# A change to a kernel

A Trainium2 kernel in raw Bass. Each change is traced through the code before it is run; then its result is given, and at the end why.

## The inputs

From the reference program:

~~~python
D_MODEL = 1024
BATCH = 1
SEQ = 256
DEPTH = 2
GRID_W = 64
CTX_LEN = 256
N_MIXERS = 4
Q_BLOCK = 128
ROPE_THETA = 10000.0
NORM_EPS = 1e-6
CONV_WIDTH = 31
CONV_PAD = CONV_WIDTH // 2
GQA_HEADS = 16
GQA_KV_HEADS = 4
GQA_GROUP = GQA_HEADS // GQA_KV_HEADS
GQA_HEAD_DIM = D_MODEL // GQA_HEADS
POOL_WINDOWS = (2, 4, 8, 16)
POOL_GROUP = D_MODEL // len(POOL_WINDOWS)
MLA_HEADS = 16
MLA_NOPE = 64
MLA_ROPE = 32
MLA_V = 64
MLA_QK = MLA_NOPE + MLA_ROPE
MLA_Q_LORA = 768
MLA_KV_LORA = 256
D_FF = 4 * D_MODEL
N_CONV = (DEPTH + 3) // N_MIXERS
N_GQA = (DEPTH + 2) // N_MIXERS
N_POOL = (DEPTH + 1) // N_MIXERS
N_MLA = DEPTH // N_MIXERS
MEM_LEN = 256
EPS = 1e-6
N_NORMS = 8
D_FF_2 = 2816
RW_HEADS = 8
RW_HEAD_DIM = 64
RW_WIDTH = RW_HEADS * RW_HEAD_DIM
RW_DECAY_RANK = 64
RW_AAA_RANK = 64
RW_GATE_RANK = 128
RW_LN_EPS = 64e-5
RW_SIZES = (RW_WIDTH, RW_WIDTH, RW_WIDTH, RW_DECAY_RANK, RW_AAA_RANK, RW_GATE_RANK)
RT_HEADS = 4
RT_KEY_DIM = 128
RT_VAL_DIM = 128
def setup_inputs(seed=0):
    out = dict(first_inputs(seed))
    for name, value in second_inputs(seed + 1).items():
        if name != "x":
            out[name + "_2"] = value
    return out
def setup_inputs(seed=0):
    import zlib
    import numpy as np
    out = dict(_drawn_inputs(seed))
    spreads = {}
    factors = {'conv_b_dw': 3.282,
     'conv_ln_b': 5.32,
     'gqa_q_norm': 8.0,
     'gqa_k_norm': 8.0,
     'rw_ln_g_2': 4.845,
     'rw_ln_b_2': 4.373,
     'rt_gn_g_2': 3.887,
     'rt_gn_b_2': 3.958,
     'dsa_q_norm_g_2': 6.167,
     'dsa_kv_norm_g_2': 8.0,
     'sc_conv_b_2': 48.675}
    for name, (base, spread) in spreads.items():
        noise = np.random.default_rng([zlib.crc32(name.encode()), seed]).standard_normal(out[name].shape)
        drawn = base * np.exp(spread * noise) if base else spread * noise
        out[name] = __import__('jax').numpy.asarray(drawn.astype(out[name].dtype))
    for name, factor in factors.items():
        out[name] = (out[name] * factor).astype(out[name].dtype)
    return out
~~~

## The kernel

This version passes the check below. Parts that the changes do not touch are left out, as marked.

~~~python
from contextlib import ExitStack, contextmanager
import numpy as np
import concourse.bass as bass
from concourse import mybir
F32 = mybir.dt.float32
F32R = mybir.dt.float32r
ACT = mybir.ActivationFunctionType
ALU = mybir.AluOpType
AX = mybir.AxisListType.X
P = 128
T = 256
D = 1024
KT = D // P
RING = 4
WHOLE = 3
HALVES = 3
# ... lines 17 to 25 left out
GROUP_PANELS = 2 * KT
# ... lines 27 to 51 left out
    at, n = {}, 0
    for name, width in table:
        at[name] = (n, width)
# ... lines 55 to 58 left out
def first_stream():
    mods, splits = "m" * GROUP_PANELS, "s" * (2 * KT)
# ... lines 61 to 66 left out
SPLIT_AT = [n for n, kind in enumerate(FIRST) if kind == "s"]
# ... lines 68 to 131 left out
    split = iter(np.concatenate([np.stack([pw1[:KT], pw1[KT:]], 1).reshape(-1, P, D), k_panels(a["conv_w_pw2"][0])]))
# ... lines 133 to 199 left out
        self.key, self.eng, self.plan, self.n = key, eng, plan, 0
    def step(self, ins, name=None):
        self.n += 1
        if name is not None:
            self.plan[self.key, name] = self.n
    def base(self, name):
        self.plan[self.key, name] = self.n
# ... lines 207 to 212 left out
def build(nc, const, vec, xs, mem, weights, out, plan):
    with ExitStack() as ctx:
# ... lines 215 to 222 left out
        split = sb("HS2", 28 + 2 * KT * T + 4 * T + 108, dt=F32R)
# ... lines 224 to 227 left out
        X = sb("X", KT, 2 * T)
# ... lines 229 to 238 left out
        ps = ctx.enter_context(nc.psum_tensor("ps", [P, 8, 512], F32))
# ... lines 240 to 243 left out
        splits_used = sem("splits_used")
        x_restored = sem("x_restored")
        pe_done, act_done, dve_done, pool_done = (sem(f"{k}_done") for k in ("pe", "act", "dve", "pool"))
        sems = {"pe": pe_done, "act": act_done, "dve": dve_done, "pool": pool_done, "native": natives_done,
                "split": splits_used}
        def at(key, name):
            return plan.get((key, name), 1)
# ... lines 251 to 282 left out
        LAT = slice(T, 2 * T)
        ACC = lambda k: ps[:, 4 + k // 2, (k % 2) * T:(k % 2 + 1) * T]
# ... lines 285 to 325 left out
        XQ, XO, XG = area(2048, 4, T), area(3072, 4, T), area(4096, KT, T)
# ... lines 327 to 329 left out
        GSQ, GRR = area(9216, 2, 512), con[:, used_up:used_up + 1024].rearrange("p (q t) -> p q t", q=2)
# ... lines 331 to 346 left out
        CHUNKS = (slice(0, 64), slice(64, P))
# ... lines 348 to 358 left out
        SQD = area(18176, 3, T)
        lo_of = lambda h: 64 * (h % 2)
        GQA_PAIRS = [(j, t) for j in range(8) for t in range(2)]
        PR2, PT2 = area(13568, 3, 2, 512), area(16640, 2, 2, 512)
        MSQ = area(19456, KT, T)
        AS2 = AS.rearrange("p (n x) e -> p n x e", x=2)
        XA_UNITS = [(h, t, 2) for h in range(4) for t in range(2)]
        DSA_ORDER = [(2 * m + x, t) for m in range(4) for t in range(2) for x in range(2)]
# ... lines 367 to 372 stand in the diff
        @block.sync
        def _(sp):
            sp.dma_start(vecs[:, :], vec).then_inc(inputs_in[1], 16)
            sp.dma_start(con[:, 0:CON_HEAD], const[:, 0:CON_HEAD]).then_inc(inputs_in[0], 16)
            total = plan.get(("panel", "total"), RING)
            for n in range(total):
                if n >= RING:
                    native, split = freed(n - RING)
                    if native:
                        sp.wait_ge(natives_done, native)
# ... lines 383 to 390 left out
        def _(pe):
# ... lines 392 to 394 left out
            def panel(i=None, back=0):
                n = NATIVE_AT[natives[0]] if natives[0] < len(NATIVE_AT) else panels[0]
                panels[0] += 1
                natives[0] += 1
                slot, value = n % RING, 16 * (n // RING + 1)
                pe.wait_ge(full[slot], value if i is None else 16 * (TURN // RING) * i + value)
                return ring[:, slot, :]
            def used(ins, name=None):
                ins.then_inc(natives_done, 1)
                if name is not None:
                    plan["native", name] = natives[0]
# ... lines 406 to 408 left out
            def feature_tile(dst, rhs, w, per_k=None, first=True, name=None):
# ... lines 410 to 413 left out
                used(ins, name)
# ... lines 415 to 423 left out
            splits = [0]
            def split_panel(i=None):
                slot = splits[0] % HALVES
                panels[0] += 1
                splits[0] += 1
                pe.wait_ge(lowers_ready, splits[0] if i is None else splits[0] + i * TURN)
                return WS[:, slot, 0, :], WS[:, slot, 1, :]
            def three_products(dst, w, cut, upper, lower, first, last):
                pe.matmul(dst, w[0][:, cut], upper, start=first, stop=False, skip_group_check=True)
                pe.matmul(dst, w[0][:, cut], lower, start=False, stop=False, skip_group_check=True)
                return pe.matmul(dst, w[1][:, cut], upper, start=False, stop=last, skip_group_check=True)
            def first_two(dsts, starts, tag, halves=lambda half, k: HS2[:, half, k, :], sums=False):
                ws = split_panel(), split_panel()
                for k in range(KT):
                    cut = slice(k * P, (k + 1) * P)
# ... lines 439 to 442 left out
                for k in range(KT):
# ... lines 444 to 450 left out
                    for dst, w in zip(dsts, ws):
                        ins = pe.matmul(dst, w[0][:, k * P:(k + 1) * P], halves(1, k), start=False, stop=(k == KT - 1),
                                        skip_group_check=True)
                        if k == KT - 1:
                            ins.then_inc(splits_used, 1)
            def split_section(tag, size):
                plan["panel", tag], plan["split", tag] = panels[0], splits[0]
                sections.append((panels[0], size))
            def split_tile(dst, name, first=True, halves=lambda half, k: HS2[:, half, k, :], ready=None):
                w = split_panel()
                for k in range(KT):
                    if ready:
                        pe.wait_ge(*after(*ready(k)))
                    ins = three_products(dst, w, slice(k * P, (k + 1) * P), halves(0, k), halves(1, k),
                                         first and k == 0, k == KT - 1)
                ins.then_inc(splits_used, 1)
                plan["split", name] = splits[0]
            def hidden_loop(tag, tiles, kinds):
                per = kinds + 1
                split_section(tag, per * tiles)
# ... lines 471 to 473 left out
                def up(t, i=None):
# ... lines 475 to 477 left out
                    for q in range(kinds):
                        w = split_panel(i)
                        for k in range(KT):
                            ins = three_products(ps[:, t % 2, q * T:(q + 1) * T], w, slice(k * P, (k + 1) * P),
                                                 HS2[:, 0, k, :], HS2[:, 1, k, :], k == 0 and q == 0, k == KT - 1)
                        ins.then_inc(splits_used, 1)
                def down(t, i=None):
                    value = d0 + steps * t + steps
                    pe.wait_ge(dve_done, value if i is None else value + i * steps * body)
                    w = split_panel(i)
                    for k in range(KT):
                        ins = three_products(ACC(k), w, slice(k * P, (k + 1) * P), HTS[:, t % 2, 0, :],
                                             HTS[:, t % 2, 1, :], i is None and t == 0 and k % 2 == 0, t == tiles - 1)
                        if t == tiles - 1 and k in (1, 3, 5):
                            s.step(ins.then_inc(pe_done, 1), f"{tag}.acc{k // 2}")
                    ins.then_inc(splits_used, 1)
# ... lines 494 to 499 left out
                plan["split", tag + ".up1"] = splits[0]
# ... lines 501 to 506 left out
                turns(n, splits)
                for t in range(2 + n * body, tiles):
                    up(t)
                    plan["split", tag + ".last_up"] = splits[0]
                    down(t - 1)
                down(tiles - 1)
                plan["split", tag + ".last"] = splits[0]
            def mod_panel(g, q):
                k, right = q // 2, q % 2
                w = panel()
# ... lines 517 to 520 left out
                for x in range(2):
                    rows = slice(32 * (2 * right + x), 32 * (2 * right + x) + 32)
                    ins = pe.matmul(ps[rows, MOD_BANK[g], :], SCP[:, k, :], w[:, x * CHUNK:(x + 1) * CHUNK], start=(k == 0),
                                    stop=(k == KT - 1), skip_group_check=True)
                used(ins, f"mod{g}")
# ... lines 526 to 569 left out
            plan["panel", "pw1"], plan["split", "pw1"] = panels[0], splits[0]
            for j in range(KT):
# ... lines 572 to 575 left out
                if j == 0:
                    first_two((ps[:, 0, :], ps[:, 1, :]), (True, True), "pw1", conv_halves)
                    plan["split", "pw1_0_1"] = splits[0]
# ... lines 579 to 620 left out
            plan["panel", "pw2"], plan["split", "pw2"] = panels[0], splits[0]
            first_two((ps[:, 0, :], ps[:, 1, :]), (True, True), "pw2", conv_halves)
            plan["split", "pw2_0"], plan["split", "pw2_1"] = splits[0], splits[0]
# ... lines 624 to 629 left out
            split_section("mlp0", len(MLP0))
# ... lines 631 to 673 left out
            def value_rows(n):
                w = split_panel()
                for k in range(4 * n, 4 * n + 4):
                    cut = slice(k % 4 * T, k % 4 * T + T)
# ... lines 678 to 683 left out
                ins.then_inc(splits_used, 1)
                plan["split", "gv"] = splits[0]
            split_section("gqa", GQA_PANELS)
            first_two((ps[:, 0, :], ps[:, 1, :]), (True, True), "gqa", conv_halves)
            plan["split", "kq0"], plan["split", "kq1"] = splits[0], splits[0]
# ... lines 689 to 710 left out
            def attention(tag, units, score, value, out_of, bias=None):
                for u in range(len(units) + 3):
# ... lines 713 to 732 left out
                    if w >= 0:
                        if w >= 4 and w % 2 == 0:
                            pe.wait_ge(dve_done, at("dve", f"{tag}_o{w - 3}"))
# ... lines 736 to 741 left out
            def paired_attention():
                n = len(GQA_PAIRS)
                for p in range(n + 3):
                    if p < n:
# ... lines 746 to 751 left out
                        for x in range(2):
                            rows = slice(64 * x, 64 * x + 64)
# ... lines 754 to 780 left out
            for j in range(KT):
# ... lines 782 to 785 left out
                if j < WHOLE:
                    feature_tile(ps[:, j % 2, 0:T], lambda k: GO[:, k, :], panel(), name=f"wo_{j}")
                    continue
                if j == WHOLE:
                    split_section("wo", KT - WHOLE)
# ... lines 791 to 796 left out
            def row_products(tag, tiles, src, wait, first=0, last=None):
                for r in range(first, last or tiles):
                    w = panel()
                    pe.wait_ge(*after(*wait(r)))
                    for k in range(KT):
                        ins = pe.matmul(ACC(k), w[:, k * P:(k + 1) * P], src(r), start=(r == 0 and k % 2 == 0),
                                        stop=(r == tiles - 1), skip_group_check=True)
                        if r == tiles - 1 and k in (1, 3, 5):
                            s.step(ins.then_inc(pe_done, 1), f"{tag}.acc{k // 2}")
                    used(ins, f"{tag}_out{r}")
            def out_tiles(tag, wait):
                order = [*range(4, KT), *range(4)]
                for j in range(KT):
                    if j == WHOLE:
                        split_section(tag + "_out", KT - WHOLE)
                        pe.wait_ge(dve_done, at("dve", "y_low"))
                    if j >= WHOLE:
                        w = split_panel()
                        for k in order:
                            ins = three_products(ACC(j), w, slice(k * P, (k + 1) * P), YU[:, k, :], YL[:, k, :],
                                                 k == order[0] and j % 2 == 0, k == order[-1])
                        ins.then_inc(splits_used, 1)
                        plan["split", f"{tag}_out{j}"] = splits[0]
                        continue
                    w = panel()
                    for k in order:
                        if j == 0:
                            pe.wait_ge(*after(*wait(k)))
                        ins = pe.matmul(ACC(j), w[:, k * P:(k + 1) * P], Y[:, k, :], start=(k == order[0] and j % 2 == 0),
                                        stop=(k == order[-1]), skip_group_check=True)
                    used(ins, f"{tag}_out{j}")
# ... lines 828 to 842 left out
            def pair(bank, name, first=None):
                if first:
                    first_two((ps[:, bank, 0:T], ps[:, bank, T:2 * T]), (True, False), first, sums=True)
                    plan["split", name] = splits[0]
# ... lines 847 to 849 left out
            def split_rows(bank, n, name):
                w = split_panel()
                for k in (2 * n, 2 * n + 1):
                    cut = slice(k % 2 * 512, k % 2 * 512 + 512)
# ... lines 854 to 859 left out
                ins.then_inc(splits_used, 1)
                plan["split", name] = splits[0]
            def memory_pair(tag, i, bank, part=range(2)):
                for x in part:
                    w = panel()
# ... lines 865 to 873 left out
                    used(ins, f"{tag}_kv{i}")
# ... lines 875 to 883 left out
            def xattn(tag):
                memory_pair(tag, 3, 3)
                for h in range(4):
                    w = panel()
                    for k in range(KT):
                        if h == 0:
                            pe.wait_ge(act_done, at("act", f"{tag}_g{k}"))
                        ins = pe.matmul(ps[:, h // 2, (h % 2) * T:(h % 2 + 1) * T], w[:, k * P:(k + 1) * P], XG[:, k, :],
                                        start=(k == 0 and h % 2 == 0), stop=(k == KT - 1), skip_group_check=True)
                    used(ins, f"{tag}_q{h}")
                    if h == 1:
                        sums_pre(tag)
                pe.wait_ge(act_done, at("act", f"{tag}_kv3"))
                pe.wait_ge(dve_done, at("dve", f"{tag}_q1"))
                attention(tag, XA_UNITS,
# ... lines 899 to 905 stand in the diff
                    pe.wait_ge(*after(*ready(q)))
                    s.step(pe.matmul(ps[:, bank + q, :], what, buf[:, 2 * q:2 * q + 2, :], start=True, stop=True).then_inc(pe_done, 1), f"{tag}_mean{q}")
            def group_squares(tag, what, sq):
                for q in range(2):
                    pe.wait_ge(act_done, at("act", f"{tag}_sq{q}"))
                    s.step(pe.matmul(ps[:, 2 + q, :], what, sq[:, q, :], start=True, stop=True).then_inc(pe_done, 1), f"{tag}_var{q}")
            ffn("f0")
            split_section("m0", M0_PANELS)
            for u in range(4):
# ... lines 915 to 972 left out
            w = panel()
            pe.wait_ge(act_done, at("act", "rw_tanh"))
            pe.wait_ge(act_done, at("act", "rt_rms1"))
            for m in range(4):
                for rows, bank in ((slice(0, 64), 0), (slice(64, P), 2)):
# ... lines 978 to 989 left out
            used(ins, "rw_low")
# ... lines 991 to 1071 left out
            def y_states(ch):
                t, a = ch // 2, 64 * (ch % 2)
                for m in range(4):
                    for x in range(2):
                        rows = slice(64 * x, 64 * x + 64)
# ... lines 1077 to 1095 left out
            def s_products(ch):
                t, lo = ch // 2, 64 * (ch % 2)
                for m in range(4):
                    for first in (True, False):
                        for x in range(2):
                            h, kl = 2 * m + x, 64 * x
                            cut = slice(h * 64, (h + 1) * 64)
# ... lines 1103 to 1144 left out
            row_products(*m0_out, 0, 4)
            row_products(*m0_out, 4, 8)
# ... lines 1147 to 1150 left out
            split_section("m1", M1_PANELS)
# ... lines 1152 to 1176 left out
            for name, dst in (("ds_qi", 6), ("ds_q", 0)):
                w = panel()
# ... lines 1179 to 1185 left out
                used(ins, name)
# ... lines 1187 to 1251 left out
        def _(act):
# ... lines 1253 to 1280 left out
            def upper(tag, n, i=None):
                split = at("split", tag) + n
                panel = SPLIT_AT[split] if split < len(SPLIT_AT) else at("panel", tag) + n
                value = 16 * (panel // RING + 1)
                act.wait_ge(full[panel % RING], value if i is None else value + i * 16 * (TURN // RING))
                if i is not None or split >= HALVES:
                    used = split - HALVES + 1
                    act.wait_ge(splits_used, used if i is None else used + i * TURN)
                act.copy(WS[:, split % HALVES, 0, :], ring[:, panel % RING, :]).then_inc(uppers_ready, 1)
            def uppers(tag, first, last):
                for n in range(first, last):
                    upper(tag, n)
            def first_uppers(tag):
                for n in range(HALVES):
                    upper(tag, n)
            def input_uppers(tag, src, wait, free, bias=None):
                if free:
                    act.wait_ge(splits_used, at("split", free))
                for k in range(KT):
# ... lines 1300 to 1302 left out
                    else:
                        ins = act.copy(HS2[:, 0, k, :], src(k))
                    s.step(ins.then_inc(act_done, 1), f"{tag}_u{k}")
            def hidden_act(tag, tiles, kinds, func, nxt=None):
# ... lines 1307 to 1311 left out
                def step_(t, i=None):
                    if kinds == 1:
                        used = q0 + after_up(t, kinds) + 1
                        act.wait_ge(splits_used, used if i is None else used + i * TURN)
# ... lines 1316 to 1323 left out
                    for n in range(after_up(t, kinds) + HALVES, after_up(t + 1, kinds) + HALVES):
                        if n < per * tiles:
                            upper(tag, n, i)
                for n in range(HALVES, after_up(0, kinds) + HALVES):
                    upper(tag, n)
# ... lines 1329 to 1335 left out
                for t in range(2 + n * body, tiles):
                    if nxt and kinds == 2 and t == tiles - 1:
                        upper(nxt, 0)
# ... lines 1339 to 1341 left out
                if nxt:
                    uppers(nxt, kinds - 1, 2)
            def mod_row(g):
                act.wait_ge(natives_done, at("native", f"mod{g}"))
                if g >= 2:
                    act.wait_ge(pe_done, at("pe", f"mod_turned{g - 2}"))
                s.step(act.copy(ROWS[:, g % 2, :], ps[:, MOD_BANK[g], :]).then_inc(act_done, 1), f"mod_row{g}")
# ... lines 1349 to 1358 left out
            for k in range(KT):
                act.wait_ge(dve_done, at("dve", f"n0_x{k}"))
                for g in range(2):
                    part = slice(g * T, (g + 1) * T)
                    s.step(act.activation(CH[:, 0, k, part], H[:, k, part], ACT.Identity, bias=MOD[:, k, g:g + 1],
                                          scale=GS[:, 0, k, g:g + 1]).then_inc(act_done, 1), f"pw1_u{k}")
            upper("pw1", 2)
            act.dma_start(con[:, CON_HEAD:CON_N], const[:, CON_HEAD:CON_N]).then_inc(inputs_in[4], 16)
            for j in range(KT):
                uppers("pw1", 2 * j + 3, min(2 * j + 5, 2 * KT))
                act.wait_ge(splits_used, at("split", f"pw1_{j}_1"))
# ... lines 1370 to 1383 left out
            s.step(act.copy(DWS[:, 0, :], v("dw", 0, TAPS * KT)).then_inc(act_done, 1), "dw_u")
            for j in range(CONV_TILES, KT):
                act.wait_ge(dve_done, at("dve", f"glu{j}"))
                s.step(act.copy(UC[:, j - CONV_TILES, 0, :, :], U[:, j, :, :]).then_inc(act_done, 1), f"high{j}")
# ... lines 1388 to 1402 left out
            upper("pw2", 2)
            for k in range(KT):
# ... lines 1405 to 1408 left out
                s.step(act.copy(CH[:, 0, k, :], H[:, k, :]).then_inc(act_done, 1), f"pw2_u{k}")
            act.activation(small[:, 1:2], eps6, ACT.Sqrt)
            for k in range(KT):
                if k + HALVES < KT:
                    upper("pw2", k + HALVES)
                elif k < KT - 1:
                    upper("mlp0", k + HALVES - KT)
                act.wait_ge(dve_done, at("dve", f"pw2_{k}"))
                s.step(act.activation(H[:, k, :], X[:, k, :], ACT.Square).then_inc(act_done, 1), f"n1sq{k}")
            upper("mlp0", 2)
            rms("n1", 8, D)
            mlp_shift = lambda layer, g: (lambda k: MOD[:, layer * 48 + 24 + k, g:g + 1])
            for k in range(KT):
                for g in range(2):
                    part = slice(g * T, (g + 1) * T)
                    act.wait_ge(dve_done, at("dve", f"n1g{k}_{g}"))
                    s.step(act.activation(CH[:, 0, k, part], H[:, k, part], ACT.Identity, bias=mlp_shift(0, g)(k)).then_inc(act_done, 1),
# ... lines 1426 to 1429 left out
            for p, (kind, t) in enumerate(MLP0):
                if kind == "up":
                    act.wait_ge(splits_used, at("split", "mlp0") + max(p + 1, 2))
# ... lines 1433 to 1435 left out
                if p + HALVES < len(MLP0):
                    upper("mlp0", p + HALVES)
                elif p < len(MLP0) - 1:
                    upper("gqa", p + HALVES - len(MLP0))
# ... lines 1440 to 1442 left out
            upper("gqa", 2)
            rms("n2", 8, D)
            for k in range(KT):
                for g in range(2):
                    part = slice(g * T, (g + 1) * T)
                    act.wait_ge(dve_done, at("dve", f"n2g{k}_{g}"))
                    s.step(act.activation(CH[:, 0, k, part], H[:, k, part], ACT.Identity, bias=MOD[:, 48 + k, g:g + 1]).then_inc(act_done, 1),
# ... lines 1450 to 1459 left out
            for u in range(UNITS):
                if u >= KEYS:
                    upper("gqa", 2 * u + 1)
                act.wait_ge(splits_used, at("split", f"kq{u}"))
# ... lines 1464 to 1472 left out
                if KEYS <= u < UNITS - 1:
                    upper("gqa", 2 * u + 2)
# ... lines 1475 to 1481 left out
            act.wait_ge(splits_used, at("split", "gv"))
            for q in range(2):
                s.step(act.copy(GV[:, 2 * q:2 * q + 2, :], ps[:, 4 + q, :].rearrange("p (t c) -> p t c", t=2)).then_inc(act_done, 1), "gv")
# ... lines 1485 to 1498 left out
            def pt(tag, units, w):
# ... lines 1500 to 1503 left out
                s.step(act.copy(PT[:, w % 2, 0:L], ps[:, 4 + w % 2, 0:L]).then_inc(act_done, 1), f"{tag}_pt{w}")
            n_pairs = len(GQA_PAIRS)
            for p in range(n_pairs + 3):
                w = p - 2
                if 0 <= w < n_pairs:
# ... lines 1509 to 1511 left out
                    for x in range(2):
                        s.step(act.copy(PT2[:, w % 2, x, :], ps[:, 4 + x, :]).then_inc(act_done, 1), f"gqa_pt{w}")
# ... lines 1514 to 1518 left out
            def output_upper(j):
                if j < KT - WHOLE:
                    upper("wo", j)
                elif j < KT - 1:
                    upper("mlp1", j - KT + WHOLE)
            for b in range(4):
                act.wait_ge(dve_done, at("dve", f"gqa_o{4 * b + 3}"))
                s.step(act.copy(HS2[:, 0, 2 * b:2 * b + 2, :], GO[:, 2 * b:2 * b + 2, :]).then_inc(act_done, 1), f"go_high{b}")
            squares("n3", lambda k: X[:, k, LAT], lambda k: H[:, k, LAT], KT, ("dve", "wo_{}"), output_upper)
            upper("mlp1", 2)
# ... lines 1529 to 1533 left out
            def scaled(tag, k):
                s.step(act.activation(TMP[:, k, :], ACC(k), ACT.Identity, scale=POST_GAIN[tag](k)).then_inc(act_done, 1), f"{tag}_s{k}")
            def post_norm(tag, ready, nxt=None, last=False, cast=()):
                for b in range(4):
                    for n in cast if b == 2 else ():
                        upper(tag + "_out", n)
                    act.wait_ge(*after(*ready(b)))
                    s.step(act.activation(H[:, 2 * b:2 * b + 2, LAT], ps[:, 4 + b, :].rearrange("p (k t) -> p k t", k=2),
                                          ACT.Square).then_inc(act_done, 1), f"{tag}sq{b}")
                for k in range(4 if last else 0):
                    scaled(tag, k)
                if nxt:
                    upper(nxt, 2)
                rms(tag, T, D)
                for k in range(4, KT if last else 4):
                    scaled(tag, k)
# ... lines 1550 to 1559 left out
            def pre_norm(tag, gain, wait, first=False):
# ... lines 1561 to 1565 left out
                if first:
                    upper(tag, 2)
# ... lines 1568 to 1573 left out
            def ffn(tag, which, wait, nxt=None):
                pre_norm(tag, gain_of(which), wait, tag == "f0")
                hidden_act(tag, FF2_TILES, 2, ACT.Silu, nxt)
                post_norm(tag, lambda b: ("pe", f"{tag}.acc{b}") if b < 3 else ("split", tag + ".last"), nxt, tag == "f3")
            def memory_out(tag, i, bank):
                if i < 2:
                    evacuate(f"{tag}_kv{i}", "native", XK[:, 2 * i:2 * i + 2, :], ps[:, bank, :].rearrange("p (x t) -> p x t", x=2))
                else:
                    half = slice((2 * i - 4) * P, (2 * i - 2) * P)
                    evacuate(f"{tag}_kv{i}", "native", XV[:, :, half].rearrange("p t (x c) -> p t x c", x=2),
                             ps[:, bank, :].rearrange("p (x t c) -> p t x c", x=2, t=2))
            def xattn(tag, which, wait, nxt):
                for k in range(KT):
                    act.wait_ge(*after(*wait(k)))
                    s.step(act.activation(XG[:, k, :], XL(k), ACT.Identity, scale=gain_of(which - 1)(k)).then_inc(act_done, 1), f"{tag}_g{k}")
                for b in range(4):
                    square_pair(tag, b)
                memory_out(tag, 3, 3)
# ... lines 1592 to 1600 stand in the diff
                    s.step(act.activation(sq[:, q, :], buf[:, 2 * q:2 * q + 2, :], ACT.Square).then_inc(act_done, 1), f"{tag}_sq{q}")
            def group_roots(tag, rr, n, eps):
                for q in range(2):
                    act.wait_ge(pe_done, at("pe", f"{tag}_var{q}"))
                    s.step(act.activation(rr[:, q, :], ps[:, 2 + q, :], ACT.Sqrt, bias=eps, scale=1.0 / n).then_inc(act_done, 1), f"{tag}_rms{q}")
            ffn("f0", 0, lambda k: ("dve", f"mlp1_x{k}"), "m0")
            pre_norm("m0", gain_of(2), added("f0"))
            uppers("m0", 3, 11)
# ... lines 1609 to 1612 left out
            act.wait_ge(splits_used, at("split", "rt_v"))
# ... lines 1614 to 1643 left out
            act.wait_ge(natives_done, at("native", "rw_low"))
            for q in range(2):
                s.step(act.copy(RWG[:, 2 * q:2 * q + 2, :], ps[:, 4 + q, :].rearrange("p (m t) -> p m t", m=2)).then_inc(act_done, 1), "rw_g")
# ... lines 1647 to 1669 left out
            def halves(product, t, name, dst):
                act.wait_ge(pe_done, at("pe", name))
                for ch in range(2):
                    s.step(act.copy(dst[CHUNKS[ch]], SOLVE(t, ch, product)).then_inc(act_done, 1), name)
# ... lines 1674 to 1683 left out
            for t in range(2):
                halves(0, t, f"rw_tv{t}", TV[:, t, :])
                act.wait_ge(pe_done, at("pe", f"rw_ta{t}"))
                for ch in range(2):
                    at_t = t * P + 64 * ch
                    s.step(act.copy(TAT[:, :, at_t:at_t + 64], ps[:, 4 * t + 2 * ch + 1, 0:T].rearrange("p (m t) -> p m t", m=4)).then_inc(act_done, 1), f"rw_ta{t}")
            for t in range(2):
                act.wait_ge(pe_done, at("pe", f"rw_y{t}"))
                for x in range(2 - t):
                    s.step(act.copy(YR[CHUNKS[x], :, t * P:(t + 1) * P],
# ... lines 1694 to 1697 left out
            post_norm("m0", lambda b: ("pe", f"m0.acc{b}") if b < 3 else ("native", "m0_out7"))
# ... lines 1699 to 1704 left out
            s.step(act.copy(KI, ps[:, 3, 0:T]).then_inc(act_done, 1))
# ... lines 1706 to 1718 left out
            act.wait_ge(natives_done, at("native", "ds_qi"))
            for q in range(2):
                s.step(act.copy(QI[:, 2 * q:2 * q + 2, :], ps[:, 6 + q, :].rearrange("p (m t) -> p m t", m=2)).then_inc(act_done, 1), "ds_qi")
            act.wait_ge(natives_done, at("native", "ds_q"))
            for q in range(2):
                s.step(act.copy(DQ[:, 2 * q:2 * q + 2, :], ps[:, q, :].rearrange("p (m t) -> p m t", m=2)).then_inc(act_done, 1), "ds_q")
# ... lines 1725 to 1735 left out
            act.wait_ge(natives_done, at("native", "ds_uv"))
            for q in range(2):
                s.step(act.copy(Y[:, 2 * q:2 * q + 2, :], ps[:, q, :].rearrange("p (m t) -> p m t", m=2)).then_inc(act_done, 1), f"yc{q}")
            act.wait_ge(dve_done, at("dve", "yd3"))
            s.step(act.copy(YU[:, 4:KT, :], Y[:, 4:KT, :]).then_inc(act_done, 1), "y_high1")
            act.wait_ge(act_done, at("act", "yc1"))
            s.step(act.copy(YU[:, 0:4, :], Y[:, 0:4, :]).then_inc(act_done, 1), "y_high0")
            uppers("m1_out", 0, HALVES)
            act.activation(small[:, 1:2], eps6, ACT.Sqrt)
            post_norm("m1", lambda b: ("split" if b else "native", f"m1_out{2 * b + 1}"), cast=range(HALVES, KT - WHOLE))
# ... lines 1746 to 1748 left out
        def _(dve):
# ... lines 1750 to 1783 left out
            def lower(tag, n, i=None):
                split = at("split", tag) + n
                panel = SPLIT_AT[split] if split < len(SPLIT_AT) else at("panel", tag) + n
                dve.wait_ge(uppers_ready, split + 1 if i is None else split + 1 + i * TURN)
                dve.tensor_tensor(WS[:, split % HALVES, 1, :], ring[:, panel % RING, :],
                                  WS[:, split % HALVES, 0, :].bitcast(F32), ALU.subtract).then_inc(lowers_ready, 1)
            def first_lowers(tag):
                for n in range(HALVES):
                    lower(tag, n)
            def lowers(tag, first, last):
                for n in range(first, last):
                    lower(tag, n)
            def input_lowers(tag, src, bias=None):
                for k in range(KT):
                    dve.wait_ge(act_done, at("act", f"{tag}_u{k}"))
                    high = HS2[:, 0, k, :].bitcast(F32)
                    if bias:
                        ins = dve.scalar_tensor_tensor(out=HS2[:, 1, k, :], in0=src(k), scalar=bias(k), in1=high,
                                                       op0=ALU.add, op1=ALU.subtract)
                    else:
                        ins = dve.tensor_tensor(HS2[:, 1, k, :], src(k), high, ALU.subtract)
# ... lines 1805 to 1811 left out
            def inverse_root(tag, nxt):
                restored[0] += 1
                dve.wait_ge(act_done, at("act", f"{nxt}_sq3"))
# ... lines 1815 to 1820 left out
            def hidden_dve(tag, tiles, kinds, nxt=None, held_x=None):
# ... lines 1822 to 1826 left out
                def step_(t, i=None):
# ... lines 1828 to 1830 left out
                    if held and kinds == 1 and not first:
                        lower(tag, held[0], i)
                    step = lambda n: d0 + steps * t + n if i is None else d0 + steps * t + n + i * steps * body
                    gate, other = ps[:, t % 2, 0:T], ps[:, t % 2, (kinds - 1) * T:kinds * T]
                    if kinds == 2:
                        up = q0 + after_up(t, kinds) + 1
                        dve.wait_ge(splits_used, up if i is None else up + i * TURN)
# ... lines 1838 to 1842 left out
                        if i is not None or t >= 2:
                            used = q0 + per * (t - 1) + kinds
                            dve.wait_ge(splits_used, used if i is None else used + i * TURN)
                        dve.wait_ge(dve_done, step(2))
                    dve.wait_ge(act_done, a0 + t + 1 if i is None else a0 + t + 1 + i * body)
                    if kinds == 1 and (i is not None or t >= 2):
                        used = q0 + per * (t - 1) + kinds
                        dve.wait_ge(splits_used, used if i is None else used + i * TURN)
# ... lines 1851 to 1854 left out
                    s.step(dve.tensor_tensor(HTS[:, t % 2, 1, :], HT[:, t % 2, :], HTS[:, t % 2, 0, :].bitcast(F32),
                                             ALU.subtract).then_inc(dve_done, 1))
                    for n in held if first else held[2 - kinds:]:
                        lower(tag, n, i)
                for n in range(HALVES, after_up(0, kinds) + HALVES):
                    lower(tag, n)
# ... lines 1861 to 1872 left out
                if nxt:
                    lowers(nxt, 0, 2)
# ... lines 1875 to 1903 left out
            for k in range(KT):
                for g in range(2):
                    part = slice(g * T, (g + 1) * T)
# ... lines 1907 to 1910 left out
                s.step(dve.tensor_tensor(CH[:, 1, k, :], CV[:, k, :], CH[:, 0, k, :].bitcast(F32), ALU.subtract).then_inc(dve_done, 1),
# ... lines 1912 to 1946 left out
            s.step(dve.tensor_tensor(DWS[:, 1, :], v("dw", 0, TAPS * KT), DWS[:, 0, :].bitcast(F32), ALU.subtract).then_inc(dve_done, 1), "dw_l")
            for j in range(CONV_TILES, KT):
                dve.wait_ge(act_done, at("act", f"high{j}"))
                s.step(dve.tensor_tensor(UC[:, j - CONV_TILES, 1, :, :], U[:, j, :, :], UC[:, j - CONV_TILES, 0, :, :].bitcast(F32),
                                         ALU.subtract).then_inc(dve_done, 1), f"rest{j}")
# ... lines 1952 to 1960 left out
            for k in range(KT):
                s.step(dve.tensor_tensor(CV[:, k, :], CV[:, k, :], RS[:, 1, :], ALU.subtract).then_inc(dve_done, 1), f"ln_c{k}")
# ... lines 1963 to 1965 left out
            lower("pw2", 0)
            diagonal_roots("ln")
            dve.wait_ge(pe_done, at("pe", "ln_root1"))
            for k in range(KT):
                halves = CV[:, k, :].rearrange("p (g t) -> p g t", g=2)
                s.step(dve.tensor_tensor(halves, halves, by_half, ALU.mult).then_inc(dve_done, 1), f"ln_n{k}")
                if k == 0:
                    lower("pw2", 1)
# ... lines 1974 to 1979 left out
            lower("pw2", 2)
            for k in range(KT):
                dve.wait_ge(act_done, at("act", f"pw2_u{k}"))
                s.step(dve.tensor_tensor(CH[:, 1, k, :], H[:, k, :], CH[:, 0, k, :].bitcast(F32),
                                         ALU.subtract).then_inc(dve_done, 1), f"pw2_l{k}")
            next_lower = lambda j: lower("pw2", j + HALVES) if j + HALVES < KT else lower("mlp0", j + HALVES - KT)
            for j in range(KT):
                if j < KT - 1:
                    next_lower(j)
                dve.wait_ge(splits_used, at("split", f"pw2_{j}"))
# ... lines 1990 to 1995 left out
            for k in range(KT):
                dve.wait_ge(act_done, at("act", f"mlp0_u{k}"))
                for g in range(2):
                    part = slice(g * T, (g + 1) * T)
                    s.step(dve.scalar_tensor_tensor(out=CH[:, 1, k, part], in0=H[:, k, part], scalar=mod(0, 3, k, g),
                                                    in1=CH[:, 0, k, part].bitcast(F32), op0=ALU.add,
                                                    op1=ALU.subtract).then_inc(dve_done, 1), f"mlp0_l{k}")
            for p, (kind, t) in enumerate(MLP0):
                got = ps[:, TILE_BANK[p % 4], :]
                if kind == "up":
# ... lines 2006 to 2012 left out
                    s.step(dve.tensor_tensor(HID[:, slot, 1, :], RELU2[:, t % 2, :], HID[:, slot, 0, :].bitcast(F32),
                                             ALU.subtract).then_inc(dve_done, 1), f"mlp0_h{t}")
                else:
                    dve.wait_ge(splits_used, at("split", "mlp0") + p + 1)
# ... lines 2017 to 2019 left out
                if p + HALVES < len(MLP0):
                    lower("mlp0", p + HALVES)
                elif p < len(MLP0) - 1:
                    lower("gqa", p + HALVES - len(MLP0))
                if kind == "down" and 26 <= t < 31:
                    fold_square("n2", t - 25)
            lower("gqa", 2)
            mod_norm("n2", 2, (0, 1))
            for k in range(KT):
                dve.wait_ge(act_done, at("act", f"gqa_u{k}"))
                for g in range(2):
                    part = slice(g * T, (g + 1) * T)
                    s.step(dve.scalar_tensor_tensor(out=CH[:, 1, k, part], in0=H[:, k, part], scalar=mod(1, 0, k, g),
                                                    in1=CH[:, 0, k, part].bitcast(F32), op0=ALU.add,
                                                    op1=ALU.subtract).then_inc(dve_done, 1), f"gqa_l{k}")
# ... lines 2035 to 2054 left out
            lower("gqa", 7)
            kq_rotated(0)
            lower("gqa", 8)
# ... lines 2058 to 2060 left out
            lower("gqa", 11)
# ... lines 2062 to 2069 left out
            def attention(tag, units, scale, out_src, out_dst):
                for u in range(len(units) + 3):
# ... lines 2072 to 2087 left out
                    if w >= 0 and w % 2:
                        dve.wait_ge(pe_done, at("pe", f"{tag}_pv{w}"))
                        s.step(dve.tensor_copy(out_dst(w), out_src(w)).then_inc(dve_done, 1), f"{tag}_o{w}")
# ... lines 2091 to 2119 left out
            for b in range(4):
                dve.wait_ge(act_done, at("act", f"go_high{b}"))
                two_heads = slice(2 * b, 2 * b + 2)
                s.step(dve.tensor_tensor(HS2[:, 1, two_heads, :], GO[:, two_heads, :], HS2[:, 0, two_heads, :].bitcast(F32),
                                         ALU.subtract).then_inc(dve_done, 1), "go_low")
            def output_lower(j):
                if j < KT - WHOLE:
                    lower("wo", j)
                else:
                    lower("mlp1", j - KT + WHOLE)
            for j in range(KT):
                if j < WHOLE:
                    output_lower(j)
                dve.wait_ge(*after("native" if j < WHOLE else "split", f"wo_{j}"))
# ... lines 2134 to 2143 left out
            for k in range(KT):
                if k < 6:
                    dve.wait_ge(pe_done, at("pe", f"mlp1.acc{k // 2}"))
                else:
                    dve.wait_ge(splits_used, at("split", "mlp1.last"))
                gated_add(ACC(k), mod(1, 5, k, 1), k, 1, f"mlp1_x{k}")
# ... lines 2150 to 2165 left out
            def lower_inputs(tag, gain, k0, k1, folds=(0, 5)):
                for k in range(k0, k1):
# ... lines 2168 to 2170 left out
                    s.step(dve.scalar_tensor_tensor(out=HS2[:, 1, k, :], in0=X[:, k, LAT], scalar=gain(k),
                                                    in1=HS2[:, 0, k, :].bitcast(F32), op0=ALU.mult,
                                                    op1=ALU.subtract).then_inc(dve_done, 1), f"{tag}_l{k}")
            def fold_squares(tag, nxt=None):
# ... lines 2175 to 2180 left out
                if nxt:
                    lower(nxt, 2)
                dve.wait_ge(act_done, at("act", tag + "rms"))
            def post_norm(tag, nxt=None, gain=None):
                if restored[0]:
                    dve.wait_ge(x_restored, restored[0])
                fold_squares(tag, nxt if gain else None)
                def rooted(k, n=1):
                    part = X[:, k:k + n, LAT]
                    root = RS[:, 0, 0:T].unsqueeze(1).to_broadcast([P, n, T])
                    s.step(dve.tensor_tensor(part, part, root, ALU.mult).then_inc(dve_done, 1), f"{tag}_r{k + n - 1}")
                def added(k):
                    dve.wait_ge(dve_done, at("dve", f"{tag}_r{k if k < 2 else k | 1}"))
                    s.step(dve.scalar_tensor_tensor(out=X[:, k, LAT], in0=ACC(k), scalar=POST_GAIN[tag](k), in1=X[:, k, LAT],
                                                    op0=ALU.mult, op1=ALU.add).then_inc(dve_done, 1), f"{tag}_z{k}")
                rooted(0)
                added(0)
                rooted(1)
                rooted(2, 2)
                added(1)
                added(2)
                rooted(4, 2)
                added(3)
                added(4)
                rooted(6, 2)
                for k in range(5, KT):
                    added(k)
                if gain:
                    lower_inputs(nxt, gain, 0, KT)
                else:
                    for i in range(3):
                        fold(nxt, i)
                s.step(dve.scalar_tensor_tensor(out=RS[:, 1, LAT], in0=RS[:, 0, 0:T], scalar=EPS, in1=RS[:, 0, 0:T],
                                                op0=ALU.mult, op1=ALU.mult).then_inc(dve_done, 1))
                dve.wait_ge(dve_done, s.n)
# ... lines 2216 to 2226 left out
            def ffn(tag, nxt=None, gain=None, held_x=None):
                pre_invert(tag)
                hidden_dve(tag, FF2_TILES, 2, nxt, held_x)
                if nxt:
                    post_norm(tag, nxt, gain)
                else:
                    last_post_norm(tag)
            def xattn(tag, which, nxt, gain, held_x):
                pre_invert(tag)
                inverse_root(held_x, tag)
                for b in range(4):
                    restore(held_x, b)
                for q in range(2):
# ... lines 2240 to 2245 stand in the diff
                for q in range(2):
                    dve.wait_ge(pe_done, at("pe", f"{tag}_mean{q}"))
                    pairs = buf[:, 2 * q:2 * q + 2, :]
                    s.step(dve.scalar_tensor_tensor(out=pairs, in0=ps[:, bank + q, :].rearrange("p (m t) -> p m t", m=2),
                                                    scalar=-1.0 / n, in1=pairs, op0=ALU.mult, op1=ALU.add).then_inc(dve_done, 1), f"{tag}_cen{q}")
            def normed(tag, buf, rr, gain, shift, q):
                dve.wait_ge(act_done, at("act", f"{tag}_rms{q}"))
                pairs = buf[:, 2 * q:2 * q + 2, :]
                s.step(dve.reciprocal(rr[:, q, :], rr[:, q, :]).then_inc(dve_done, 1))
# ... lines 2255 to 2261 left out
            lower("f0", 2)
            ffn("f0", "m0", norm_gain(2))
            pre_invert("m0")
            for u in range(4):
                lowers("m0", 2 * u + 3, 2 * u + 5)
                dve.wait_ge(splits_used, at("split", f"rt_qk{u}"))
                s.step(dve.tensor_tensor(two(RQK[:, u, :]), two(ps[:, u % 2, :]), both(1), ALU.mult).then_inc(dve_done, 1), f"rt_raw{u}")
            inverse_root("f0", "m0")
            for n in range(4):
                lower("m0", 11 + n)
# ... lines 2272 to 2286 left out
            for u in range(2):
                lowers("m0", 15 + 2 * u, 17 + 2 * u)
                dve.wait_ge(splits_used, at("split", f"rt_g{u}"))
# ... lines 2290 to 2293 left out
            for u in range(7):
                lowers("m0", 19 + 2 * u, min(21 + 2 * u, M0_PANELS))
                dve.wait_ge(splits_used, at("split", f"rw_p{u}"))
# ... lines 2297 to 2299 left out
                s.step(dve.tensor_tensor(P2[:, 2 * u:2 * u + 2, :], RAW[:, u % 2, :, 0:T], now, ALU.subtract).then_inc(dve_done, 1))
# ... lines 2301 to 2330 left out
            s.step(dve.tensor_tensor(EX, LC, EN, ALU.subtract).then_inc(dve_done, 1), "rw_excl")
# ... lines 2332 to 2354 left out
            def retention(n):
                if n < 4:
                    part = GRR.rearrange("p q (n t) -> p q n t", n=4)[:, :, n, :]
                    dve.wait_ge(act_done, at("act", "rt_rms1"))
                    s.step(dve.reciprocal(part, part).then_inc(dve_done, 1))
# ... lines 2360 to 2387 left out
            for t in range(2):
                units = slice(8 * t, 8 * t + 8)
# ... lines 2390 to 2410 left out
            for ch in range(4):
                t, lo = ch // 2, 64 * (ch % 2)
                rows = slice(lo, lo + 64)
# ... lines 2414 to 2445 left out
            post_norm("m0", "x0")
# ... lines 2447 to 2451 left out
            dve.wait_ge(splits_used, at("split", "ds_cq"))
            s.step(dve.tensor_tensor(CQ, two(ps[:, 0, :]), both(1), ALU.mult).then_inc(dve_done, 1), "ds_cq")
            lowers("m1", 5, 7)
            dve.wait_ge(splits_used, at("split", "ds_ki"))
# ... lines 2456 to 2461 left out
            for u in range(6):
# ... lines 2463 to 2465 left out
                dve.wait_ge(splits_used, at("split", f"sc_p{u}"))
# ... lines 2467 to 2518 left out
            for half in (1, 0):
                dve.wait_ge(act_done, at("act", f"y_high{half}"))
                part = slice(4 * half, 4 * half + 4)
                s.step(dve.tensor_tensor(YL[:, part, :], Y[:, part, :], YU[:, part, :].bitcast(F32), ALU.subtract).then_inc(dve_done, 1), "y_low")
            lowers("m1_out", 0, KT - WHOLE)
            post_norm("m1", "x1")
# ... lines 2525 to 2570 left out
    plan = {}
    for _ in range(2):
        nc = bacc.Bacc("TRN2", target_bir_lowering=False, num_devices=1)
        ins = [nc.dram_tensor(n, arrays[n].shape, F32, kind="ExternalInput").ap() for n in arrays]
# ... lines 2575 to 2584 left out
~~~

## The check

Each version is built for the chip and then run in the instruction-level simulator with its race detector on. The run must end, and the outputs must be finite and agree with the reference within bounds. A version can fail by a data race, a semaphore race, a deadlock, NaN or inf, wrong values, a read of memory that it has not written, or a refusal by the build. The simulator fills memory that was never written with NaN and refuses most reads of bytes that still belong to an earlier tile. The race detector takes semaphore waits and drains, with what follows from them, as order. Queue order serves between TensorE's matmuls and transposes, except in the row-tile case below; on another engine it does not order a compute instruction's write after an earlier compute instruction's read, whatever the distance. It also counts as data races, when nothing orders them, two engines on one PSUM bank and 32-partition quadrant, reads included; two matmuls from different row tiles of one tiling mode into one bank and quadrant; and two Pool instructions in which different Q7 cores both read or both write the same 16 partitions, the cores being counted from each operand's start partition. A wait on an engine's compute instruction covers its earlier compute instructions. Most reads of SBUF or PSUM bytes last written under another tensor's name are refused, padding included.

## Change 1, to the kernel above

~~~diff
--- before.py
+++ after.py
@@ -367,6 +367,7 @@
         stored = HID[:, :, :, :].rearrange("p a b c -> p (a b c)")
         YU = HS2[:, 1, :, :]
         YL = stored[:, 5184:5184 + KT * T].rearrange("p (k t) -> p k t", k=KT)
+        XOL = stored[:, 4124:4124 + 4 * T].rearrange("p (k t) -> p k t", k=4)
         BIR, IDR = HTS[:, 0, :, :], HTS[:, 1, 0, 0:P]
         DSA_UNITS = [(h, t, t + 1) for h in range(8) for t in range(2)]
         block = ctx.enter_context(nc.Block())
@@ -899,7 +900,23 @@
                           lambda u: (XQ[:, u // 2, (u % 2) * P:(u % 2 + 1) * P], XK[:, u // 2, :]),
                           lambda u, l: XV[:, l, (u // 2) * P:(u // 2 + 1) * P],
                           lambda u: ps[:, 6 + u // 2 % 2, (u % 2) * P:(u % 2 + 1) * P])
-                row_products(tag, 4, lambda r: XO[:, r, :], lambda r: ("dve", f"{tag}_o7"))
+                first_row = panel()
+                for k in range(KT):
+                    if k in (0, 4, 6):
+                        pe.wait_ge(dve_done, at("dve", f"{tag}_o{max(k + 1, 3)}"))
+                    ins = pe.matmul(ACC(k), first_row[:, k * P:(k + 1) * P], XO[:, 0, :], start=(k % 2 == 0), stop=False,
+                                    skip_group_check=True)
+                used(ins)
+                split_section(tag + "_out", 3)
+                for r in range(1, 4):
+                    pe.wait_ge(dve_done, at("dve", f"{tag}_low{max(r, 2)}"))
+                    w = split_panel()
+                    for k in range(KT):
+                        ins = three_products(ACC(k), w, slice(k * P, (k + 1) * P), YU[:, r, :], XOL[:, r, :], False, r == 3)
+                        if r == 3 and k in (1, 3, 5):
+                            s.step(ins.then_inc(pe_done, 1), f"{tag}.acc{k // 2}")
+                    ins.then_inc(splits_used, 1)
+                    plan["split", f"{tag}_out{r}"] = splits[0]
                 sums_post(tag)
             def group_means(tag, buf, what, bank, ready):
                 for q in range(2):
@@ -1592,9 +1609,14 @@
                 root(tag)
                 act.activation(small[:, 1:2], eps6, ACT.Exp)
                 attention(tag, XA_UNITS, P ** -0.5)
+                upper(tag + "_out", 0)
+                for part in (slice(1, 3), slice(3, 4)):
+                    act.wait_ge(dve_done, at("dve", f"{tag}_o{2 * part.stop - 1}"))
+                    s.step(act.copy(YU[:, part, :], XO[:, part, :]).then_inc(act_done, 1), f"{tag}_high{part.stop - 1}")
+                    upper(tag + "_out", part.stop - 2)
                 act.activation(small[:, 1:2], eps6, ACT.Sqrt)
                 uppers(nxt, 0, 2)
-                post_norm(tag, lambda b: ("pe", f"{tag}.acc{b}") if b < 3 else ("native", f"{tag}_out3"), nxt)
+                post_norm(tag, lambda b: ("pe", f"{tag}.acc{b}") if b < 3 else ("split", f"{tag}_out3"), nxt)
             def group_squares(tag, buf, sq):
                 for q in range(2):
                     act.wait_ge(dve_done, at("dve", f"{tag}_cen{q}"))
@@ -2240,6 +2262,12 @@
                     dve.wait_ge(natives_done, at("native", f"{tag}_q{2 * q + 1}"))
                     s.step(dve.tensor_tensor(XQ[:, 2 * q:2 * q + 2, :], two(ps[:, q, :]), both(1), ALU.mult).then_inc(dve_done, 1), f"{tag}_q{q}")
                 attention(tag, XA_UNITS, P ** -0.5, lambda w: ps[:, 6 + w // 2 % 2, 0:T], lambda w: XO[:, w // 2, :])
+                lower(tag + "_out", 0)
+                for part in (slice(1, 3), slice(3, 4)):
+                    dve.wait_ge(act_done, at("act", f"{tag}_high{part.stop - 1}"))
+                    s.step(dve.tensor_tensor(XOL[:, part, :], XO[:, part, :], YU[:, part, :].bitcast(F32),
+                                             ALU.subtract).then_inc(dve_done, 1), f"{tag}_low{part.stop - 1}")
+                    lower(tag + "_out", part.stop - 2)
                 lowers(nxt, 0, 2)
                 post_norm(tag, nxt, gain)
             def centered(tag, buf, n, bank):
~~~

### Trace

1. The diff in order:
 - Views: `XOL` is added at elements 4124 to 5148 of flattened `HID`, shape [128, 4, 256].
 - PE `xattn`: four native panels become one native panel (row 0) and three split panels (rows 1 to 3). It touches banks 4 to 7, `natives_done`, `splits_used`, `lowers_ready`, `pe_done` and the plan names `_out`, `_out1` to `_out3`.
 - ACT `xattn`: copies `XO` rows 1, 2 and 3 into `YU`, casts three uppers, and the last post-norm gate moves from native to split.
 - DVE `xattn`: writes `XOL` rows 1 to 3 and makes three lowers.

2. Which outputs does `o{n}` stand for? DVE runs `tensor_copy(out_dst(w), ...)` for odd `w`, with `out_dst = XO[:, w // 2, :]`. So o1, o3, o5 and o7 write XO rows 0, 1, 2 and 3. Their sources `6 + w // 2 % 2` are banks 6, 7, 6 and 7.

3. Does the first row start too early on PSUM? The wait is `o{max(k + 1, 3)}` at k = 0, 4, 6, giving o3, o5, o7.
 - k = 0..3 write banks 4 and 5 and read XO row 0, written at o1, which o3 covers.
 - k = 4, 5 write bank 6, last read by o5.
 - k = 6, 7 write bank 7, last read by o7.
 - Banks 4 and 5 held the transposes that ACT copies by `PT[:, w % 2, 0:L], ps[:, 4 + w % 2, 0:L]`. The last value product consumes PT of unit 7, so PE needs pt7 before it, and pt6 is earlier on ACT. The PE line for that wait is left out, but the retained value product depends on it.
 No bank is entered before its reader is done on the printed waits.

4. Accumulation bits: the Trainium skill's PSUM page says `first_mm` clears a whole bank over the quadrants written, and a matmul without it overwrites clear bits. `start=(k % 2 == 0)` clears each of banks 4 to 7 once, at its left half. k = 1, 3, 5, 7 then overwrite the other half. Rows 1 to 3 call `three_products(..., False, r == 3)`, so no later clear occurs and all ten products add. `stop=False` on row 0 is harmless. The sum is xo·w for row 0, and upper·upper + upper·lower + lower·upper for the others, close to fp32.

5. Operands. Is row r multiplied by its own weights? Panel order in the stream was out0, out1, out2, out3 and stays so; one `panels[0]` step is made per row. `upper` reads `ring[:, panel % RING, :]`, with `panel = at("panel", tag) + n`. If the native row is panel F, the section starts at F+1, and n = 0, 1, 2 give F+1, F+2, F+3, rows 1, 2, 3. `FIRST` is no issue unless a split number is below `len(SPLIT_AT)`; these sections come after the first stream. `YU` belongs to the F32R tensor. `XOL` shares `stored` with `YL`, already a matmul operand beside `YU`. The subtraction bitcasts only the upper operand to F32, as the types need.

6. Cast names: for `slice(1, 3)`, stop = 3: ACT waits o5, writes YU rows 1 and 2, names high2, then upper 1. For `slice(3, 4)`: o7, row 3, high3, upper 2. DVE: lower 0; wait high2, rows 1 and 2, low2, lower 1; wait high3, row 3, low3, lower 2. PE waits `low{max(r, 2)}`: low2, low2, low3. Every name has a producer, so the default of 1 is not met here. XO row 1 is covered at o5 because a wait covers earlier DVE instructions.

7. Are uppers and lowers counted in split order? Say the section begins at split S. ACT issues S, S+1, S+2, then `uppers(nxt, 0, 2)` gives S+3, S+4, and `post_norm` gives S+5 by `upper(nxt, 2)`. DVE issues the same six, the last in `fold_squares(tag, nxt if gain else None)`. The m0 and m1 post-norms pass no `nxt`, so nothing of the following section is cast before S. The printed `lowers_ready` waits in PE use the count `splits[0]`: S+1, S+2, S+3. Adding three splits also leaves slot numbers modulo 3 unchanged, and the panel number modulo 4 stays.

8. Deadlock? S needs `splits_used` at S-2, already reached by the mixer. F+3 needs F-1 freed, a query panel consumed before attention. F+4 needs F freed, after o7, and DVE issues o7 before any new wait. S+3 waits for row 1 on PE; row 1 needs low2 and the lower of S, both ahead of `lowers(nxt, 0, 2)` on DVE and fed by ACT instructions ahead of `uppers(nxt, 0, 2)`. S+4 waits for row 2, which needs only lower S+1 as well. Row 3 needs low3 and lower S+2, also ahead. The chain descends with no cycle. `freed` is in left-out lines; it evidently returns both a native and a split count, and the new section is registered by `split_section(tag + "_out", 3)`.

9. Write-after-read on YU, which is half 1 of HS2. Earlier PE reads are mixer products; o5 follows a value product on PE after them, so ACT's wait on o5 covers them and DVE's old lower writes. Afterwards DVE's `lower_inputs` rewrites HS2 half 1: it comes after `fold_squares` waits for `tag + "rms"`, and ACT reaches that after square 3, gated by split `_out3`. PE's last YU read is therefore complete, as is DVE's read at low3, which PE waited on.

10. XOL bytes: does another live value sit at 4124? `YL` begins at 5184, and XOL ends at 5148, so they are disjoint. The number 4124 equals 28 + 2·KT·T, where the `HS2` tensor may place `HTS`; HID's own placement is left out. If the bytes are HTS's, hidden tiles of the preceding feed-forward are finished and the next one writes HTS before reading it, after its PE `up` tile, itself after row 3. BIR and IDR also sit in HTS, and a feed-forward lies between x0 and m1. XOL is written and read under one name, and row 0 is never read. Either placement closes; another unseen occupant cannot be excluded.

11. Removed waits: all four rows used to wait o7. PE now still passes o7 at k = 6, so everything after is as late. `("native", f"{tag}_out3")` disappears; its printed user was the ACT post-norm, changed to split. DVE post-norm reads ACC(6) and ACC(7) only after rms. acc0, acc1, acc2 are incremented at r = 3 for k = 1, 3, 5, the last writes of banks 4, 5, 6; ACT then reads a bank PE has left.

12. Weighing: no fault follows from the printed lines. The riskiest new access is the DVE write to XOL over bytes of HID with unseen neighbours; its ordering is closed by `dve.wait_ge(act_done, at("act", f"{tag}_high{part.stop - 1}"))` and PE's wait on low2/low3. The early opening of banks 6 and 7 is closed by the o5 and o7 waits. The forecast is a pass, with the hidden placement as the remaining doubt.

Verdict before the run: it passes the check (chance of passing: 83 in 100).

### Result

The version passed the check. It also gave the right result on a Trainium2 chip.

## Why change 1 passed

A near version failed with a data race:

~~~text
PsumBankConflict: PSUM bank conflict (core 0): PE WRITE(ps) and the earlier DVE READ(ps) both use PSUM bank 6, partitions 0-31, and nothing orders them: the earlier instruction is DVE instruction #1470 and engine PE is only synchronized with DVE instructions through #1469.
Prior Instruction I-18667 : DVE TensorCopy wait:S[pe_done]>=247 out=[dt.float32@arena_set+3584:[[22528, 128], [1, 256]]] in=[dt.float32@ps_set+3072:[[4096, 128], [1, 256]]]  update:S[dve_done]++1
[cut]
~~~

From that version to this one:

~~~diff
--- before.py
+++ after.py
@@ -901,5 +901,11 @@
                           lambda u, l: XV[:, l, (u // 2) * P:(u // 2 + 1) * P],
                           lambda u: ps[:, 6 + u // 2 % 2, (u % 2) * P:(u % 2 + 1) * P])
-                row_products(tag, 4, lambda r: XO[:, r, :], lambda r: ("dve", f"{tag}_o1"), 0, 1)
+                first_row = panel()
+                for k in range(KT):
+                    if k in (0, 4, 6):
+                        pe.wait_ge(dve_done, at("dve", f"{tag}_o{max(k + 1, 3)}"))
+                    ins = pe.matmul(ACC(k), first_row[:, k * P:(k + 1) * P], XO[:, 0, :], start=(k % 2 == 0), stop=False,
+                                    skip_group_check=True)
+                used(ins)
                 split_section(tag + "_out", 3)
                 for r in range(1, 4):
~~~

The place that could most easily break is the output product of row 0, which starts while attention is still emptying banks 6 and 7. `ACC(k)` puts k = 4, 5 in bank 6 and k = 6, 7 in bank 7. Attention results leave through `ps[:, 6 + w // 2 % 2, 0:T]`, so o5 is the last read of bank 6 and o7 the last of bank 7.

The passing loop waits `{tag}_o{max(k + 1, 3)}` at k = 0, 4, 6: o3, o5, o7. Each wait comes before the first write of the bank concerned.

The near version waited only for o1. Its message names a DVE TensorCopy reading `ps_set+3072`; 3072 / 512 is bank 6. It writes `arena_set+3584`, which fits `XO = area(3072, 4, T)` at row 2 (3072 + 512), hence o5. PE was ordered only through #1469, one instruction short of #1470. The writer is likely the k = 4 matmul; the message gives it no id.

The rule is in the check and the message: two engines on one bank and quadrant must be ordered, reads included. The Trainium skill's PSUM page says the same of the chip, where such a pair raises a hardware error if the two accesses happen at the same time. The near version on a chip: not run.

The trace in hindsight. The forecast was right. Step 3 decided it: o3, o5 and o7 stand before banks 4, 6 and 7, and the near version failed at bank 6, where the o5 wait was missing. Step 7 is false in "The m0 and m1 post-norms pass no `nxt`": DVE calls `post_norm("m0", "x0")` and `post_norm("m1", "x1")`. What stops the early cast is the missing gain, in `fold_squares(tag, nxt if gain else None)`; the conclusion stands. Step 3's pt7 wait, step 5's end of the first stream, step 8's `freed` and step 10's owner of element 4124 rested on left-out lines. The pass settles in the simulator that these do no harm, and the chip gave the right result. Step 12 ranked `XOL` above the bank opening, though only the latter is shown to break.

To carry over. When a product is moved to start before the previous stage ends, list each PSUM bank it writes and check that a wait before the first write of that bank covers the last read by another engine, not merely the wait for its input operand.
